# A change to a kernel

A Trainium2 kernel in Tile for eight cores. Each change is traced through the code before it is run; then its result is given, and at the end why.

## The inputs

From the reference program:

~~~python
D_MODEL = 1024
BATCH = 1
SEQ = 512
DEPTH = 1
D_RNN = 1024
RNN_BLOCKS = 4
RNN_BW = D_RNN // RNN_BLOCKS
CONV_W = 4
LRU_C = 8.0
ATT_GROUPS = ((128, 1), (512, 4), (2048, 16))
N_GROUPS = len(ATT_GROUPS)
ATT_HEADS = 8
ATT_HEAD_DIM = 64
ATT_W = ATT_HEADS * ATT_HEAD_DIM
ATT_BLOCK = 128
OFF_XR = 0
OFF_YR = OFF_XR + D_RNN
OFF_Q = OFF_YR + D_RNN
OFF_K = OFF_Q + N_GROUPS * ATT_W
OFF_V = OFF_K + N_GROUPS * ATT_W
OFF_GA = OFF_V + N_GROUPS * ATT_W
OFF_GB = OFF_GA + D_MODEL
N_IN = OFF_GB + D_MODEL
N_EXPERTS = 32
TOP_K = 4
D_FF = D_MODEL
SWIGLU_ALPHA = 1.702
SWIGLU_LIMIT = 7.0
MOE_BLOCK = 128
PLE_DIM = 256
ALPHA = (2.0 * DEPTH) ** 0.25
BETA = (8.0 * DEPTH) ** -0.25
LN_EPS = 1e-5
kernel_name = 'hybrid_rglru_dilated_attn_moe_deepnorm'
_first_inputs = setup_float32
_narrow_inputs = setup_float32
~~~

The reference program's inputs, by name, type and shape, before any split over the cores:

~~~text
x: bfloat16 [1, 512, 1024]
p: bfloat16 [1, 1, 512, 256]
w_in: bfloat16 [1, 1024, 8704]
conv_w: bfloat16 [1, 4, 1024]
conv_b: bfloat16 [1, 1024]
w_rg: bfloat16 [1, 4, 256, 256]
b_rg: bfloat16 [1, 1024]
w_ig: bfloat16 [1, 4, 256, 256]
b_ig: bfloat16 [1, 1024]
lru_lambda: bfloat16 [1, 1024]
w_rnn_out: bfloat16 [1, 1024, 1024]
w_att_out: bfloat16 [1, 512, 1024]
w_out: bfloat16 [1, 1024, 1024]
ln1_g: bfloat16 [1, 1024]
ln1_b: bfloat16 [1, 1024]
w_router: bfloat16 [1, 1024, 32]
b_router: bfloat16 [1, 32]
w_gate: bfloat16 [1, 32, 1024, 1024]
b_gate: bfloat16 [1, 32, 1024]
w_up: bfloat16 [1, 32, 1024, 1024]
b_up: bfloat16 [1, 32, 1024]
w_down: bfloat16 [1, 32, 1024, 1024]
b_down: bfloat16 [1, 32, 1024]
ln2_g: bfloat16 [1, 1024]
ln2_b: bfloat16 [1, 1024]
w_ple: bfloat16 [1, 256, 1024]
w_ple_gate: bfloat16 [1, 1024, 1024]
b_ple_gate: bfloat16 [1, 1024]
ln3_g: bfloat16 [1, 1024]
ln3_b: bfloat16 [1, 1024]
~~~

## The kernel

This version passes the check below. Lines that stand in the diff are not repeated here, as marked.

~~~python
from contextlib import ExitStack
import numpy as np
import ml_dtypes
# ... lines 4 to 9 stand in the diff
AX = mybir.AxisListType
ALPHA = 2.0 ** 0.25
EPS = 1e-5
# ... lines 13 to 19 stand in the diff
def input_shard_spec():
    return {
        "p": (None, None, ALL, None),
        "conv_w": (None, None, ("core_a", "core_b")),
        "conv_b": (None, ("core_a", "core_b")),
        "w_rg": (None, ("core_a", "core_b"), None, "hbm"),
        "w_ig": (None, ("core_a", "core_b"), None, "hbm"),
        "b_rg": (None, ALL),
        "b_ig": (None, ALL),
        "lru_lambda": (None, ALL),
        "w_gate": (None, ALL, None, None),
        "w_up": (None, ALL, None, None),
        "w_down": (None, ALL, None, None),
        "b_gate": (None, ALL, None),
        "b_up": (None, ALL, None),
    }
def _constants():
    i = np.arange(128)
    cols = {}
    cols["ident"] = np.eye(128)
    cols["tri"] = (i[:, None] < i[None, :]).astype(np.float32)
    cols["ones"] = np.ones((128, 128))
    cols["iota"] = np.tile(i[None, :], (128, 1))
    sel = np.zeros((128, 4, 64))
    for b in range(4):
        for a in range(16):
            sel[a::16, b, b * 16 + a] = 1.0
    cols["sel"] = sel.reshape(128, 256)
    cols["pair"] = 0.5 * (i[:, None] % 64 == i[None, :] % 64)
    causal = i[:, None] >= i[None, :]
    cols["m2"] = np.where(causal & ((i[:, None] - i[None, :]) % 4 == 0), 0.0, NEG)
    return cols
def kernel(tc, ins, outs):
    nc = tc.nc
    pid = nc.partition_id()
    cols = _constants()
    offs, pos = {}, 0
    for k_, v_ in cols.items():
        offs[k_] = (pos, v_.shape[1])
        pos += v_.shape[1]
    table = nc.inline_tensor(np.concatenate(list(cols.values()), 1).astype(ml_dtypes.bfloat16))
    with ExitStack() as es:
        cp = es.enter_context(tc.tile_pool(name="cp", bufs=1))
        wp = es.enter_context(tc.tile_pool(name="wp", bufs=WBUFS))
        ex = es.enter_context(tc.tile_pool(name="ex", bufs=1))
        mix = tc.tile_pool(name="mix", bufs=1)
        mx = mix.__enter__()
        ps = tc.tile_pool(name="ps", bufs=4, space=bass.MemoryType.PSUM)
        pp = ps.__enter__()
        def c(name):
            o, n = offs[name]
            return consts[:, o:o + n]
        def f2k(name):
            return mx.tile([128, 512], F32, name=name, tag="f2k", bufs=6)
        def mmt():
            return pp.tile([128, 512], F32, name="mm")
        def tpt():
            return pp.tile([128, 1024], BF, name="tp", tag="mm")
        consts = cp.tile([128, pos], BF, name="consts")
        ident = consts[:, 0:128]
        xs = [mx.tile([128, 1024], BF, name=f"xs{r}", tag="f2k", bufs=6) for r in range(4)]
        x_v = ins["x"][0].rearrange("(i r) d -> i r d", r=4)
        w_in = ins["w_in"][0]
# ... lines 83 to 89 stand in the diff
        for r in range(4):
            nc.sync.dma_start(out=xs[r][:], in_=x_v[:, r, :])
        nc.scalar.dma_start(out=vrow[64:72, :], in_=ins["conv_w"][0].rearrange("k (h p) -> (k h) p", p=128))
        nc.scalar.dma_start(out=vrow[72:74, :], in_=ins["conv_b"][:, :].rearrange("o (h p) -> (o h) p", p=128))
        nc.scalar.dma_start(out=vrow[74:75, :], in_=ins["b_rg"][:, :])
        nc.scalar.dma_start(out=vrow[75:76, :], in_=ins["b_ig"][:, :])
        nc.scalar.dma_start(out=vrow[76:77, :], in_=ins["lru_lambda"][:, :])
# ... lines 97 to 105 stand in the diff
        wga = mx.tile([128, 8, 128], BF, name="wga")
        wgb = mx.tile([128, 8, 128], BF, name="wgb")
        wrg = mx.tile([128, 2, 128], BF, name="wrg")
        wig = mx.tile([128, 2, 128], BF, name="wig")
        load_cols(wxr, (pid // 2) * 256, 256, nc.sync)
        for g in range(2):
            load_cols(wq01[:, :, g * 64:(g + 1) * 64], OFF_Q + g * 512 + pid * 64, 64, nc.sync)
        for g in range(2):
            load_cols(wk01[:, :, g * 64:(g + 1) * 64], OFF_K + g * 512 + pid * 64, 64, nc.sync)
        nc.scalar.dma_start(out=wrg[:], in_=ins["w_rg"][0, 0].rearrange("(k p) c -> p k c", p=128))
        nc.scalar.dma_start(out=wig[:], in_=ins["w_ig"][0, 0].rearrange("(k p) c -> p k c", p=128))
        load_cols(wq2[:], OFF_Q + 2 * 512 + pid * 64, 64, nc.sync)
        load_cols(wk2[:], OFF_K + 2 * 512 + pid * 64, 64, nc.sync)
        nc.scalar.dma_start(out=consts[:, 128:], in_=table[:, 128:])
        for g in range(3):
            load_cols(wv[:, :, g * 64:(g + 1) * 64], OFF_V + g * 512 + pid * 64, 64, nc.sync)
        load_cols(wyr, OFF_YR + pid * 128, 128, nc.sync)
        load_cols(wga, OFF_GA + pid * 128, 128, nc.sync)
        load_cols(wgb, OFF_GB + pid * 128, 128, nc.sync)
        flight = []
        def piece(dst, src):
            d = nc.sync.dma_start(out=dst, in_=src)
            if len(flight) >= INFLIGHT:
                tc.add_manual_dep(d.ins, flight[-INFLIGHT].ins.name,
# ... lines 130 to 143 stand in the diff
        xr = mx.tile([128, 2, 515], BF, name="xr")
        k0 = mx.tile([128, 512], BF, name="k0")
        k1 = mx.tile([128, 512], BF, name="k1")
        nc.vector.memset(xr[:, :, 0:3], 0.0)
        nc.vector.memset(k0[64:128, :], 0.0)
        nc.vector.memset(k1[0:64, :], 0.0)
        m0 = mx.tile([128, 4, 512], BF, name="m0")
        m1 = mx.tile([128, 128], BF, name="m1")
        nc.gpsimd.memset(m0[:], 0.0)
        nc.gpsimd.memset(m1[:], 0.0)
        fill = nc.gpsimd.to_reg(NEG)
        for r in range(4):
            mv_ = m0[:, r, :].rearrange("p (r j) -> p r j", r=4)
            nc.gpsimd.affine_select(mv_, mv_, [[-1, 4], [-4, 128]], ALU.is_ge, fill, base=r, channel_multiplier=4)
            nc.gpsimd.affine_select(mv_, mv_, [[1, 4], [4, 128]], ALU.is_ge, fill, base=128 - r, channel_multiplier=-4)
        nc.gpsimd.affine_select(m1[:], m1[:], [[-1, 128]], ALU.is_ge, fill, base=0, channel_multiplier=1)
# ... lines 160 to 172 stand in the diff
        nc.gpsimd.dma_start(out=br[:], in_=ins["b_router"][:, :])
        mhalf = ex.tile([128, 1], F32, name="mhalf")
        nc.vector.memset(mhalf[:], -0.5)
        quarter = mx.tile([128, 1], F32, name="quarter")
# ... lines 177 to 183 stand in the diff
        diag = mx.tile([128, 8, 128], BF, name="diag")
        xT = mx.tile([128, 8, 512], BF, name="xT")
        xc = mx.tile([128, 2, 512], BF, name="xc")
        qA = mx.tile([128, 512], BF, name="qA")
# ... lines 188 to 203 stand in the diff
            nc.tensor.matmul(pw[:], lhsT=warm[:, 0:128], rhs=warm[:], start=True, stop=True)
        for r in range(4):
            tp = tpt()
            for k in range(8):
                nc.tensor.transpose(tp[:, k * 128:(k + 1) * 128], xs[r][:, k * 128:(k + 1) * 128], ident)
            for h, cp_ in ((0, nc.vector.tensor_copy), (1, nc.scalar.copy)):
                cp_(xT[:, h * 4:(h + 1) * 4, :].rearrange("p k (i r) -> p k r i", r=4)[:, :, r, :],
                    tp[:, h * 512:(h + 1) * 512].rearrange("p (k i) -> p k i", k=4))
        tp = tpt()
        nc.tensor.transpose(tp[:, 0:128], vrow[:], ident)
        nc.vector.tensor_copy(vec[:], tp[:, 0:77])
        lam = vec[:, 76:77]
        nc.scalar.activation(sm[:, 0:1], lam, ACT.Abs)
        nc.scalar.activation(sm[:, 1:2], sm[:, 0:1], ACT.Exp, scale=-1.0)
        nc.scalar.activation(sm[:, 2:3], sm[:, 1:2], ACT.Ln, bias=1.0)
        nc.vector.tensor_scalar(sm[:, 3:4], lam, -1.0, 0.0, ALU.mult, ALU.max)
        nc.vector.tensor_add(sm[:, 4:5], sm[:, 2:3], sm[:, 3:4])
        nc.vector.tensor_scalar(sm[:, 5:6], sm[:, 4:5], -4.0, None, ALU.mult)
        nc.vector.tensor_scalar(sm[:, 6:8], vec[:, 74:76], 0.5, None, ALU.mult)
        for q in range(8):
            nc.vector.tensor_scalar(diag[:, q, :], ident, vec[:, 64 + q:65 + q], None, ALU.mult)
        for h in range(2):
            pz = mmt()
            zmm(pz[:], wxr[:, :, h * 128:(h + 1) * 128])
            nc.scalar.copy(xr[:, h, 3:515], pz[:])
        pz = mmt()
        zmm(pz[:], wq01)
        nc.vector.tensor_copy(qA[:], pz[:])
        for h in range(2):
            pz = mmt()
            for k in range(4):
                nc.tensor.matmul(pz[:], lhsT=diag[:, 2 * k + h, :], rhs=xr[:, h, k:k + 512], start=(k == 0), stop=(k == 3))
            nc.scalar.activation(xc[:, h, :], pz[:], ACT.Identity, bias=vec[:, 72 + h:73 + h])
        pz = mmt()
        zmm(pz[:], wk01)
        nc.vector.tensor_copy(k0[0:64, :], pz[0:64, :])
        nc.vector.tensor_copy(k1[64:128, :], pz[64:128, :])
        th = []
        for i, w in enumerate((wrg, wig)):
            pz = mmt()
            for h in range(2):
                nc.tensor.matmul(pz[:], lhsT=w[:, h, :], rhs=xc[:, h, :], start=(h == 0), stop=(h == 1))
            t_ = f2k(f"th{i}")
            nc.scalar.activation(t_[:], pz[:], ACT.Tanh, bias=sm[:, 6 + i:7 + i], scale=0.5)
            th.append(t_)
        a_t, bx = th
        nc.scalar.activation(a_t[:], a_t[:], ACT.Exp, bias=sm[:, 5:6], scale=sm[:, 5:6])
        a2 = f2k("a2")
        nc.vector.tensor_mul(a2[:], a_t[:], a_t[:])
        nc.vector.scalar_tensor_tensor(bx[:], bx[:], 1.0, xc[:, bass.ds(pid % 2, 1), :].rearrange("p o t -> p (o t)"),
                                       ALU.add, ALU.mult)
        nc.scalar.activation(a2[:], a2[:], ACT.Sqrt, bias=quarter[:], scale=-0.25)
        pz = mmt()
        zmm(pz[0:64, :], wq2)
        nc.vector.tensor_copy(qC[:], pz[0:64, :])
        pz = mmt()
        zmm(pz[0:64, :], wk2)
        nc.vector.tensor_copy(k2[:], pz[0:64, :])
        sc = {}
        def scores(r):
            s = sc[r] = pp.tile([128, 1024], F32, name="s", bufs=2)
            nc.tensor.matmul(s[:, 0:512], lhsT=ident, rhs=m0[:, r, :], start=True, stop=False)
            nc.tensor.matmul(s[:, 0:512], lhsT=dil(qA[:], r), rhs=k0[:].rearrange("p (j r) -> p r j", r=4), start=False, stop=True)
            nc.tensor.matmul(s[:, 512:640], lhsT=ident, rhs=m1[:], start=True, stop=False)
            nc.tensor.matmul(s[:, 512:640], lhsT=dil(qA[:], r), rhs=dil(k1[:], r), start=False, stop=True)
            nc.tensor.matmul(s[:, 640:768], lhsT=ident, rhs=c("m2"), start=True, stop=False)
            nc.tensor.matmul(s[:, 640:768], lhsT=dil(qC[:], r), rhs=dil(k2[:], r), start=False, stop=True)
# ... lines 271 to 277 stand in the diff
            sc[r] = pe
        def attend(r):
            pe = sc[r]
# ... lines 281 to 287 stand in the diff
                lv = vv[:, j, 0:64] if j < 4 else vv[:, r, (j - 3) * 64:(j - 2) * 64]
                nc.tensor.matmul(po[0:64, 0:128], lhsT=lv, rhs=pt[:, j * 128:(j + 1) * 128], start=(j == 0), stop=(j == 5))
            nc.vector.tensor_copy(oT_v[:, r, :], po[0:64, 0:128])
        def merge_gate(i, w):
            pz = mmt()
            zmm(pz[:], w)
            nc.scalar.activation(sg[:, i, :], pz[:], ACT.Tanh, scale=0.5)
            nc.vector.tensor_scalar(sg[:, i, :], sg[:, i, :], 0.5, 0.5, ALU.mult, ALU.add)
        scores(0)
        scores(1)
        nc.vector.tensor_mul(bx[:], bx[:], a2[:])
        hh = f2k("hh")
        nc.vector.tensor_tensor_scan(hh[:], a_t[:], bx[:], 0.0, ALU.mult, ALU.add)
        for h in range(2):
            pz = mmt()
            for r2 in range(2):
                for k in range(8):
                    nc.tensor.matmul(pz[:, r2 * 192:(r2 + 1) * 192], lhsT=dil(xT[:, k, :], 2 * h + r2), rhs=wv[:, k, :],
                                     start=(k == 0), stop=(k == 7))
            nc.scalar.copy(vv[:, 2 * h:2 * h + 2, :].rearrange("p r d -> p (r d)"), pz[:, 0:384])
        pz = mmt()
        zmm(pz[:], wyr)
        yr = f2k("yr")
        y2 = f2k("y2")
        G0 = 0.7978845608028654
        nc.scalar.copy(yr[:], pz[:])
        nc.scalar.activation(y2[:], pz[:], ACT.Square)
        attend(0)
        scores(2)
        nc.vector.tensor_scalar(y2[:], y2[:], 0.044715 * G0, G0, ALU.mult, ALU.add)
        nc.vector.tensor_mul(y2[:], y2[:], yr[:])
        nc.scalar.activation(y2[:], y2[:], ACT.Tanh)
        nc.vector.scalar_tensor_tensor(y2[:], y2[:], 1.0, yr[:], ALU.add, ALU.mult)
        nc.vector.scalar_tensor_tensor(hp[:], y2[:], 0.5, hh[:], ALU.mult, ALU.mult)
        merge_gate(0, wga)
        attend(1)
        scores(3)
# ... lines 325 to 333 stand in the diff
            i0 = cc.remote_dma_broadcast_einops(g_all[:, 0], sg[:, 0, :], remote_sem=cc.sems[0], rearrange=a2a)
            i1 = cc.remote_dma_broadcast_einops(g_all[:, 1], sg[:, 1, :], remote_sem=cc.sems[1], rearrange=a2a)
            i3 = cc.remote_dma_broadcast_einops(o_all[:], oT[:], remote_sem=cc.sems[3],
                                                rearrange="R (b a) (S t) -> S (R a) b t", sizes={"a": 16})
            cc.wait_inc(cc.sems[0], i0, acquire=[g_all[:, 0]])
            cc.wait_inc(cc.sems[1], i1, acquire=[g_all[:, 1]])
            cc.wait_inc(cc.sems[2], i2, acquire=[h_all[:]])
            cc.wait_inc(cc.sems[3], i3, acquire=[o_all[:]])
# ... lines 342 to 355 stand in the diff
        nc.vector.tensor_mul(t2[:], yb[:], g_all[:, 1].rearrange("p r t -> p (r t)"))
        nc.vector.tensor_add(mg[:].rearrange("p r t -> p (r t)"), t1[:], t2[:])
        pair = ex.tile([128, 128], F32, name="pair")
        nc.vector.tensor_copy(pair[:], c("pair"))
# ... lines 360 to 366 stand in the diff
            nc.vector.bn_stats(bs[:], res[:])
            mv = ex.tile([128, 8], F32, name="mv", bufs=2)
            nc.vector.bn_aggr(mv[:, 0:2], bs[:])
            nc.vector.tensor_scalar(mv[:, 1:2], mv[:, 1:2], EPS, None, ALU.add)
            nc.tensor.matmul(pq[:, 0:2], lhsT=pair[:], rhs=mv[:, 0:2], start=True, stop=True)
            nc.vector.tensor_copy(mv[:, 2:4], pq[:, 0:2])
            nc.vector.tensor_sub(mv[:, 4:5], mv[:, 0:1], mv[:, 2:3])
            nc.vector.scalar_tensor_tensor(mv[:, 5:6], mv[:, 4:5], mv[:, 4:5], mv[:, 3:4], ALU.mult, ALU.add)
            nc.gpsimd.tensor_tensor(mv[:, 6:7], mv[:, 5:6], mhalf[:], ALU.pow)
            nc.vector.scalar_tensor_tensor(res[:], res[:], mv[:, 2:3], gb[0][:], ALU.subtract, ALU.mult)
            for o in outs_:
# ... lines 378 to 389 stand in the diff
        ps2 = tc.tile_pool(name="ps2", bufs=4, space=bass.MemoryType.PSUM, reuse_waits="tile")
        pp = ps2.__enter__()
        def mm2():
            return pp.tile([128, 512], F32, name="mm")
        def tp2():
            return pp.tile([128, 1024], BF, name="tp", bufs=2)
        x_all = mo.tile([128, 8, 512], BF, name="x_all", tag="land")
        x1l = mo.tile([128, 512], BF, name="x1l")
        nc.vector.tensor_sub(x1l[:], x1[:], x1h[:])
        G = mo.tile([64, 32], BF, name="G")
        G_all = mo.tile([128, 4, 32], BF, name="G_all")
        ccx = tc.collective(replica_groups=GROUPS, shared_outs=[x_all[:], G_all[:]], sems=2)
        cc = ccx.__enter__()
        ix = cc.remote_dma_broadcast_einops(x_all[:], x1h[:], remote_sem=cc.sems[0],
                                            repeat="R (c a) f -> S (R a) c f", sizes={"a": 16})
        xhT = mo.tile([128, 2, 512], BF, name="xhT")
        for i, xx in enumerate((x1h, x1l)):
            tp = tp2()
            for j in range(4):
                nc.tensor.transpose(tp[:, j * 128:(j + 1) * 128], xx[:, j * 128:(j + 1) * 128], ident)
            (nc.vector.tensor_copy if i else nc.scalar.copy)(xhT[:, i, :], tp[:, 0:512])
        pl = mm2()
        nc.tensor.matmul(pl[0:64, 0:32], lhsT=c("ones")[0:1, 0:64], rhs=br[:], start=True, stop=False)
        for i in range(2):
            for j in range(4):
                for q in range(2):
                    nc.tensor.matmul(pl[0:64, 0:32], lhsT=xhT[:, i, j * 128 + q * 64:j * 128 + (q + 1) * 64],
                                     rhs=wr[:, q * 4 + j, :], start=False, stop=(i == 1 and j == 3 and q == 1))
        lg = mo.tile([64, 32], F32, name="lg")
        nc.vector.tensor_copy(lg[:], pl[0:64, 0:32])
        top = mo.tile([64, 8], F32, name="top")
        nc.vector.max(top[:], lg[:])
        msk = mo.tile([64, 32], F32, name="msk")
        nc.vector.tensor_scalar(msk[:], lg[:], top[:, 3:4], None, ALU.is_ge)
        rs = mo.tile([64, 4], F32, name="rs")
        nc.vector.tensor_scalar(rs[:, 0:1], top[:, 0:1], -1.0, None, ALU.mult)
        nc.scalar.activation(lg[:], lg[:], ACT.Exp, bias=rs[:, 0:1])
        nc.vector.tensor_mul(lg[:], lg[:], msk[:])
# ... lines 428 to 438 stand in the diff
        nc.gpsimd.dma_start(out=bd[:], in_=ins["b_down"][0])
        bpg = mo.tile([1, 1024], BF, name="bpg")
# ... lines 441 to 448 stand in the diff
        nc.vector.tensor_scalar(mk[:], Gl[:], 0.0, None, ALU.is_gt)
        pc = mm2()
        for b in range(4):
# ... lines 452 to 499 stand in the diff
                nc.vector.tensor_scalar(ub[:], ub[:], -7.0, 7.0, ALU.max, ALU.min)
# ... lines 501 to 526 stand in the diff
            for q in range(2):
# ... lines 528 to 540 stand in the diff
            nc.tensor.matmul(ph[q * 64:(q + 1) * 64, :], lhsT=GT[:], rhs=bd[:, q * 512:(q + 1) * 512], start=True, stop=False)
        for q in range(2):
            for b in range(4):
                nc.tensor.matmul(ph[q * 64:(q + 1) * 64, :], lhsT=c("sel")[:, b * 64:(b + 1) * 64],
                                 rhs=p_all[:, b, q * 512:(q + 1) * 512], start=False, stop=(b == 3))
        nc.vector.scalar_tensor_tensor(r2[:], x1[:], ALPHA, ph[:], ALU.mult, ALU.add)
        x2 = mo.tile([128, 512], F32, name="x2")
        x2h = mo.tile([128, 512], BF, name="x2h")
        layer_norm(pp, mm2(), r2, ln2, [x2h, x2])
        x2T = mo.tile([128, 4, 128], BF, name="x2T")
        tp = tp2()
        for j in range(4):
            nc.tensor.transpose(tp[:, j * 128:(j + 1) * 128], x2h[:, j * 128:(j + 1) * 128], ident)
        nc.vector.tensor_copy(x2T[:].rearrange("p k t -> p (k t)"), tp[:, 0:512])
        r3 = ex.tile([128, 512], F32, name="res", bufs=2)
        ph = mm2()
# ... lines 557 to 563 stand in the diff
        nc.vector.scalar_tensor_tensor(r3[:], x2[:], ALPHA, tt[:], ALU.mult, ALU.add)
        xo = mo.tile([128, 512], BF, name="xo")
        layer_norm(pp, mm2(), r3, ln3, [xo])
        every = mo.tile([128, 8, 512], BF, name="every", tag="land")
        with tc.collective(replica_groups=GROUPS, shared_outs=[every[:]], sems=1) as cc:
            inc = cc.remote_dma_broadcast_einops(every[:], xo[:], remote_sem=cc.sems[0],
                                                 repeat="R (c a) f -> S (R a) c f", sizes={"a": 16})
            cc.wait_inc(cc.sems[0], inc, acquire=[every[:]])
        o_v = outs[0][0].rearrange("(r b a) d -> b r a d", r=8, b=4)
# ... lines 573 to 576 stand in the diff
~~~

## The check

Each version is built for the chip and then run in the instruction-level simulator with its race detector on. The run must end, and the outputs must be finite and agree with the reference within bounds. A version can fail by a data race, a semaphore race, a deadlock, NaN or inf, wrong values, a read of memory that it has not written, or a refusal by the build. The simulator fills memory that was never written with NaN and refuses most reads of bytes that still belong to an earlier tile. Tile gives a tile its slot at its first write; tiles of one tag take their slots in the order in which the code first writes them, while other ready work may be reordered; a deadlock over slots is found when the kernel is built.

## Change 1, to the kernel above

~~~diff
--- before.py
+++ after.py
@@ -4,6 +4,7 @@
 import concourse.bass as bass
 from concourse import mybir
 BF = mybir.dt.bfloat16
+I32 = mybir.dt.int32
 F32 = mybir.dt.float32
 ACT = mybir.ActivationFunctionType
 ALU = mybir.AluOpType
@@ -13,7 +14,7 @@
 GROUPS = [list(range(8))]
 NEG = -1.0e30
 OFF_YR, OFF_Q, OFF_K, OFF_V, OFF_GA, OFF_GB = 1024, 2048, 3584, 5120, 6656, 7680
-WBUFS = 7
+WBUFS = 16
 INFLIGHT = 3
 NWARM = 10
 ALL = ("core_a", "core_b", "hbm")
@@ -83,7 +84,7 @@
         def load_cols(dst, off, n, eng):
             eng.dma_start(out=dst, in_=w_in[:, bass.ds(off, n)].rearrange("(k p) c -> p k c", p=128))
         vrow = mx.tile([128, 128], BF, name="vrow")
-        warm = mx.tile([128, 512], BF, name="warm")
+        warm = mx.tile([128, 512], BF, name="warm", tag="f2k", bufs=6)
         nc.vector.memset(warm[:], 0.0)
         nc.vector.memset(vrow[:], 0.0)
         nc.scalar.dma_start(out=ident, in_=table[:, 0:128])
@@ -97,9 +98,9 @@
         nc.scalar.dma_start(out=vrow[0:32, :], in_=ins["b_gate"][0].rearrange("e (j p) -> (e j) p", p=128))
         nc.scalar.dma_start(out=vrow[32:64, :], in_=ins["b_up"][0].rearrange("e (j p) -> (e j) p", p=128))
         wxr = mx.tile([128, 8, 256], BF, name="wxr")
-        wyr = mx.tile([128, 8, 128], BF, name="wyr")
-        wq01 = mx.tile([128, 8, 128], BF, name="wq01")
-        wk01 = mx.tile([128, 8, 128], BF, name="wk01")
+        wq01 = mx.tile([128, 8, 128], BF, name="wq01", tag="wz", bufs=3)
+        wk01 = mx.tile([128, 8, 128], BF, name="wk01", tag="wz", bufs=3)
+        wyr = mx.tile([128, 8, 128], BF, name="wyr", tag="wz", bufs=3)
         wq2 = mx.tile([128, 8, 64], BF, name="wq2")
         wk2 = mx.tile([128, 8, 64], BF, name="wk2")
         wv = mx.tile([128, 8, 192], BF, name="wv")
@@ -130,14 +131,18 @@
                                   mybir.DependencyInfo(mybir.DependencyClass.Sync, mybir.DependencyReason.DATA),
                                   reason="bulk loads in flight")
             flight.append(d)
+        def half(src, q):
+            w = wp.tile([128, 8, 512], BF, name="w")
+            v = src[:, q * 512:(q + 1) * 512].rearrange("(k p) n -> p k n", p=128)
+            for k in range(0, 8, 4):
+                piece(w[:, k:k + 4, :], v[:, k:k + 4, :])
+            return w
         def big(src):
-            w = wp.tile([128, 8, 1024], BF, name="w")
-            v = src.rearrange("(k p) n -> p k n", p=128)
-            for k in range(0, 8, 2):
-                piece(w[:, k:k + 2, :], v[:, k:k + 2, :])
-            return w
+            return [half(src, q) for q in range(2)]
+        def cols_of(w, k, j):
+            return w[j // 4][:, k, (j % 4) * 128:(j % 4 + 1) * 128]
         w_rnn = big(ins["w_rnn_out"][0])
-        w_att = wp.tile([128, 8, 1024], BF, name="w")
+        w_att = wp.tile([128, 4, 1024], BF, name="w")
         for b in range(4):
             piece(w_att[:, b, :], ins["w_att_out"][0].rearrange("(r b a) n -> b r a n", r=8, b=4)[b])
         w_out = big(ins["w_out"][0])
@@ -160,13 +165,13 @@
         def own_tokens(dst, src, eng):
             for q in range(2):
                 eng.dma_start(out=dst[q * 64:(q + 1) * 64, :], in_=src[:, q * 512:(q + 1) * 512])
-        x_own = ex.tile([128, 512], BF, name="x_own")
+        x_own = mx.tile([128, 512], BF, name="x_own")
         own_tokens(x_own, ins["x"][0, bass.ds(pid * 64, 64), :], nc.gpsimd)
         def vec_rows(pool, nm):
             tl = pool.tile([128, 512], BF, name=nm)
             own_tokens(tl, ins[nm][:, :].to_broadcast([64, 1024]), nc.gpsimd)
             return tl
-        ln1 = (vec_rows(ex, "ln1_g"), vec_rows(ex, "ln1_b"))
+        ln1 = (vec_rows(mx, "ln1_g"), vec_rows(mx, "ln1_b"))
         wr = ex.tile([128, 8, 32], BF, name="wr")
         nc.gpsimd.dma_start(out=wr[:], in_=ins["w_router"][0].rearrange("(k p) e -> p k e", p=128))
         br = ex.tile([1, 32], BF, name="br")
@@ -177,7 +182,14 @@
         nc.vector.memset(quarter[:], 0.25)
         ew = []
         for e in range(4):
-            ew.append((big(ins["w_gate"][0, e]), big(ins["w_up"][0, e]), big(ins["w_down"][0, e])))
+            g_, u_, d_ = (ins[n][0, e] for n in ("w_gate", "w_up", "w_down"))
+            ge = [half(g_, 0), None]
+            ue = [half(u_, 0), None]
+            ge[1] = half(g_, 1)
+            ue[1] = half(u_, 1)
+            ew.append((ge, ue, big(d_)))
+        wple = wp.tile([128, 2, 1024], BF, name="w")
+        piece(wple[:], ins["w_ple"][0].rearrange("(k p) n -> p k n", p=128))
         wpg = big(ins["w_ple_gate"][0])
         vec = ex.tile([128, 77], F32, name="vec")
         sm = mx.tile([128, 8], F32, name="sm")
@@ -188,16 +200,16 @@
         qC = mx.tile([64, 512], BF, name="qC")
         k2 = mx.tile([64, 512], BF, name="k2")
         vv = mx.tile([128, 4, 192], BF, name="vv")
-        sg = ex.tile([128, 2, 512], BF, name="sg")
-        hp = ex.tile([128, 512], BF, name="hp")
-        oT = ex.tile([64, 512], BF, name="oT")
+        sg = mx.tile([128, 2, 512], BF, name="sg")
+        hp = mx.tile([128, 512], BF, name="hp")
+        oT = mx.tile([64, 512], BF, name="oT")
         oT_v = oT[:].rearrange("p (i r) -> p r i", r=4)
         def dil(tl, r):
             return tl.rearrange("p (i r) -> p r i", r=4)[:, r, :]
         def zmm(out, wt):
             for k in range(8):
                 nc.tensor.matmul(out, lhsT=wt[:, k, :], rhs=xT[:, k, :], start=(k == 0), stop=(k == 7))
-        front = tc.manual_schedule(engines={mybir.EngineType.PE})
+        front = tc.manual_schedule(engines={mybir.EngineType.PE, mybir.EngineType.Pool})
         front.__enter__()
         pw = mmt()
         for i in range(NWARM):
@@ -271,7 +283,7 @@
             st = mx.tile([128, 4], F32, name="st", bufs=2)
             nc.vector.tensor_reduce(st[:, 0:1], s[:, 0:768], AX.X, ALU.max)
             nc.vector.tensor_scalar(st[:, 1:2], st[:, 0:1], -0.125, None, ALU.mult)
-            pe = mx.tile([128, 768], BF, name="pe", bufs=2)
+            pe = mx.tile([128, 768], BF, name="pe", tag="wz", bufs=3)
             nc.scalar.activation(pe[:], s[:, 0:768], ACT.Exp, bias=st[:, 1:2], scale=0.125, accum_out=st[:, 2:3])
             nc.vector.reciprocal(st[:, 3:4], st[:, 2:3])
             nc.vector.tensor_scalar(pe[:], pe[:], st[:, 3:4], None, ALU.mult)
@@ -281,7 +293,7 @@
             tp = tpt()
             for j in range(6):
                 nc.tensor.transpose(tp[:, j * 128:(j + 1) * 128], pe[:, j * 128:(j + 1) * 128], ident)
-            pt = mx.tile([128, 768], BF, name="pt", bufs=2)
+            pt = mx.tile([128, 768], BF, name="pt", tag="wz", bufs=3)
             nc.scalar.copy(pt[:], tp[:, 0:768])
             po = mmt()
             for j in range(6):
@@ -325,9 +337,9 @@
         merge_gate(1, wgb)
         attend(2)
         attend(3)
-        g_all = ex.tile([128, 2, 8, 64], BF, name="g_all")
-        h_all = ex.tile([128, 8, 64], BF, name="h_all")
-        o_all = ex.tile([128, 4, 64], BF, name="o_all")
+        g_all = mx.tile([128, 2, 8, 64], BF, name="g_all")
+        h_all = mx.tile([128, 8, 64], BF, name="h_all")
+        o_all = mx.tile([128, 4, 64], BF, name="o_all")
         with tc.collective(replica_groups=GROUPS, shared_outs=[g_all[:], h_all[:], o_all[:]], sems=4) as cc:
             a2a = "R p (S t) -> S p R t"
             i2 = cc.remote_dma_broadcast_einops(h_all[:], hp[:], remote_sem=cc.sems[2], rearrange=a2a)
@@ -342,14 +354,14 @@
         ya = mmt()
         for j in range(8):
             for k in range(8):
-                nc.tensor.matmul(ya[:, j * 64:(j + 1) * 64], lhsT=w_rnn[:, k, j * 128:(j + 1) * 128], rhs=h_all[:, k, :],
+                nc.tensor.matmul(ya[:, j * 64:(j + 1) * 64], lhsT=cols_of(w_rnn, k, j), rhs=h_all[:, k, :],
                                  start=(k == 0), stop=(k == 7))
         yb = mmt()
         for j in range(8):
             for k in range(4):
                 nc.tensor.matmul(yb[:, j * 64:(j + 1) * 64], lhsT=w_att[:, k, j * 128:(j + 1) * 128], rhs=o_all[:, k, :],
                                  start=(k == 0), stop=(k == 3))
-        mg = ex.tile([128, 8, 64], BF, name="mg")
+        mg = mx.tile([128, 8, 64], BF, name="mg")
         t1 = f2k("t1")
         t2 = f2k("t2")
         nc.vector.tensor_mul(t1[:], ya[:], g_all[:, 0].rearrange("p r t -> p (r t)"))
@@ -360,7 +372,7 @@
         def by_halves(out, lhs_of, w, n=8, first=True):
             for k in range(n):
                 for q in range(2):
-                    nc.tensor.matmul(out[q * 64:(q + 1) * 64, :], lhsT=lhs_of(k), rhs=w[:, k, q * 512:(q + 1) * 512],
+                    nc.tensor.matmul(out[q * 64:(q + 1) * 64, :], lhsT=lhs_of(k), rhs=w(k, q),
                                      start=(first and k == 0), stop=(k == n - 1))
         def layer_norm(pool, pq, res, gb, outs_):
             bs = ex.tile([128, 6], F32, name="bs", bufs=2)
@@ -378,12 +390,11 @@
                 nc.vector.scalar_tensor_tensor(o[:], res[:], mv[:, 6:7], gb[1][:], ALU.mult, ALU.add)
         r1 = ex.tile([128, 512], F32, name="res", bufs=2)
         ph = mmt()
-        by_halves(ph, lambda k: mg[:, k, :], w_out)
+        by_halves(ph, lambda k: mg[:, k, :], lambda k, q: w_out[q][:, k, :])
         nc.vector.scalar_tensor_tensor(r1[:], x_own[:], ALPHA, ph[:], ALU.mult, ALU.add)
         x1 = ex.tile([128, 512], F32, name="x1")
         x1h = ex.tile([128, 512], BF, name="x1h")
         layer_norm(pp, mmt(), r1, ln1, [x1h, x1])
-        front.__exit__(None, None, None)
         ps.__exit__(None, None, None)
         mix.__exit__(None, None, None)
         mo = es.enter_context(tc.tile_pool(name="mo", bufs=1, reuse_waits="tile"))
@@ -428,11 +439,11 @@
         nc.vector.tensor_reduce(rs[:, 1:2], lg[:], AX.X, ALU.add)
         nc.vector.reciprocal(rs[:, 2:3], rs[:, 1:2])
         nc.vector.tensor_scalar(G[:], lg[:], rs[:, 2:3], None, ALU.mult)
+        for i in range(4):
+            z = mm2()
+            nc.scalar.mul(z[:], consts[:, 0:512], 0.0)
         ig = cc.remote_dma_broadcast_einops(G_all[:], G[:], remote_sem=cc.sems[1],
                                             repeat="R (b a) f -> S (R a) b f", sizes={"a": 16})
-        cc.wait_inc(cc.sems[0], ix, acquire=[x_all[:]])
-        cc.wait_inc(cc.sems[1], ig, acquire=[G_all[:]])
-        ccx.__exit__(None, None, None)
         ln2 = (vec_rows(mo, "ln2_g"), vec_rows(mo, "ln2_b"))
         ln3 = (vec_rows(mo, "ln3_g"), vec_rows(mo, "ln3_b"))
         bd = mo.tile([32, 1024], BF, name="bd")
@@ -441,8 +452,13 @@
         nc.gpsimd.dma_start(out=bpg[:], in_=ins["b_ple_gate"][:, :])
         p_own = mo.tile([64, 256], BF, name="p_own")
         nc.gpsimd.dma_start(out=p_own[:], in_=ins["p"][0, 0])
-        wple = mo.tile([128, 2, 1024], BF, name="wple")
-        nc.gpsimd.dma_start(out=wple[:], in_=ins["w_ple"][0].rearrange("(k p) n -> p k n", p=128))
+        cc.wait_inc(cc.sems[0], ix, acquire=[x_all[:]])
+        cc.wait_inc(cc.sems[1], ig, acquire=[G_all[:]])
+        ccx.__exit__(None, None, None)
+        GT = mo.tile([32, 64], BF, name="GT")
+        tp = tp2()
+        nc.tensor.transpose(tp[0:32, 0:64], G[:], ident[0:64, 0:64])
+        nc.vector.tensor_copy(GT[:], tp[0:32, 0:64])
         Gl = mo.tile([128, 4, 4], F32, name="Gl")
         nc.vector.tensor_copy(Gl[:], G_all[:, :, bass.ds(pid * 4, 4)])
         mk = mo.tile([128, 4, 4], BF, name="mk")
@@ -452,48 +468,55 @@
             for b2 in range(b):
                 nc.tensor.matmul(pc[:, b * 4:(b + 1) * 4], lhsT=c("ones"), rhs=mk[:, b2, :], start=(b2 == 0), stop=False)
             nc.tensor.matmul(pc[:, b * 4:(b + 1) * 4], lhsT=c("tri"), rhs=mk[:, b, :], start=(b == 0), stop=True)
+        for b in range(4):
+            nc.tensor.matmul(pc[:, 16:20], lhsT=c("ones"), rhs=mk[:, b, :], start=(b == 0), stop=(b == 3))
         tg = mo.tile([128, 4, 4], F32, name="tg")
         nc.vector.scalar_tensor_tensor(tg[:].rearrange("p b e -> p (b e)"), pc[:, 0:16], 1.0,
                                        mk[:].rearrange("p b e -> p (b e)"), ALU.add, ALU.mult)
         nc.vector.tensor_scalar(tg[:], tg[:], -1.0, None, ALU.add)
-        Sel = mo.tile([128, 4, 4, 128], BF, name="Sel")
-        SelG = mo.tile([128, 4, 4, 128], BF, name="SelG")
-        for b in range(4):
-            for e in range(4):
-                nc.vector.tensor_scalar(Sel[:, b, e, :], c("iota"), tg[:, b, e:e + 1], None, ALU.is_equal)
+        cnt = mo.tile([1, 4], I32, name="cnt")
+        nc.vector.tensor_scalar(cnt[:], pc[0:1, 16:20], 1.0, 128.0, ALU.max, ALU.min)
         Gh = mo.tile([128, 4, 4], F32, name="Gh")
         nc.vector.tensor_scalar(Gh[:], Gl[:], 0.5, None, ALU.mult)
-        xg = mo.tile([128, 8, 512], BF, name="xg", tag="xgp")
-        for k in range(8):
-            pg = mm2()
+        def dyn_mm(e, out, lhsT, rhs, start, stop):
+            sr, move = width[e]
+            m = nc.tensor.matmul(out.shape_from_register(sr), lhsT=lhsT, rhs=rhs.shape_from_register(sr), start=start, stop=stop)
+            tc.add_manual_dep(m.ins, move.ins.name,
+                              mybir.DependencyInfo(mybir.DependencyClass.NoSync, mybir.DependencyReason.SCHED_ONLY),
+                              reason="shape register")
+        def static_mm(e, out, lhsT, rhs, start, stop):
+            nc.tensor.matmul(out, lhsT=lhsT, rhs=rhs, start=start, stop=stop)
+        def slots(e):
+            s0 = mo.tile([128, 4, 128], BF, name="Sel", bufs=2)
+            s1 = mo.tile([128, 4, 128], BF, name="SelG", bufs=2)
             for b in range(4):
-                nc.tensor.matmul(pg[:], lhsT=x_all[:, (k // 4) * 4 + b, (k % 4) * 128:(k % 4 + 1) * 128],
-                                 rhs=Sel[:, b].rearrange("p e s -> p (e s)"), start=(b == 0), stop=(b == 3))
-            (nc.vector.tensor_copy if k % 2 else nc.scalar.copy)(xg[:, k, :], pg[:])
-        for b in range(4):
-            for e in range(4):
-                nc.vector.tensor_scalar(SelG[:, b, e, :], c("iota"), tg[:, b, e:e + 1], Gh[:, b, e:e + 1], ALU.is_equal, ALU.mult)
-        GTe = mo.tile([128, 4, 4, 128], BF, name="GTe")
-        ys = mo.tile([128, 4, 1024], BF, name="ys")
-        GT = mo.tile([32, 64], BF, name="GT")
-        tp = tp2()
-        nc.tensor.transpose(tp[0:32, 0:64], G[:], ident[0:64, 0:64])
-        nc.vector.tensor_copy(GT[:], tp[0:32, 0:64])
-        for e in range(4):
-            wg_, wu_, wd_ = ew[e]
+                nc.vector.tensor_scalar(s0[:, b, :], c("iota"), tg[:, b, e:e + 1], None, ALU.is_equal)
+            for b in range(4):
+                nc.vector.tensor_scalar(s1[:, b, :], c("iota"), tg[:, b, e:e + 1], Gh[:, b, e:e + 1], ALU.is_equal, ALU.mult)
+            return s0, s1
+        def gather(e, s0, mm_):
+            xg = mo.tile([128, 8, 128], BF, name="xg", bufs=2)
+            for q in range(2):
+                pg = mm2()
+                for k4 in range(4):
+                    for b in range(4):
+                        mm_(e, pg[:, k4 * 128:(k4 + 1) * 128], x_all[:, q * 4 + b, k4 * 128:(k4 + 1) * 128], s0[:, b, :],
+                            b == 0, b == 3)
+                (nc.vector.tensor_copy if q else nc.scalar.copy)(xg[:, q * 4:(q + 1) * 4, :].rearrange("p k s -> p (k s)"), pg[:])
+            return xg
+        def gate_up(e, xg):
             hT = mo.tile([128, 8, 128], BF, name="hT", bufs=2)
             for q in range(2):
                 pg, pu = mm2(), mm2()
                 gb = mo.tile([128, 512], BF, name="gb", bufs=2)
                 ub = mo.tile([128, 512], BF, name="ub", bufs=2)
-                for (pt_, w, sb, vo) in ((pg, wg_, gb, 0), (pu, wu_, ub, 32)):
+                for (pt_, w, sb, vo) in ((pg, ew[e][0][q], gb, 0), (pu, ew[e][1][q], ub, 32)):
                     for j4 in range(4):
                         j = q * 4 + j4
+                        js = slice(j4 * 128, (j4 + 1) * 128)
                         for k in range(8):
-                            nc.tensor.matmul(pt_[:, j4 * 128:(j4 + 1) * 128], lhsT=w[:, k, j * 128:(j + 1) * 128],
-                                             rhs=xg[:, k, e * 128:(e + 1) * 128], start=(k == 0), stop=(k == 7))
-                        nc.scalar.activation(sb[:, j4 * 128:(j4 + 1) * 128], pt_[:, j4 * 128:(j4 + 1) * 128], ACT.Identity,
-                                             bias=vec[:, vo + e * 8 + j:vo + e * 8 + j + 1])
+                            dyn_mm(e, pt_[:, js], w[:, k, js], xg[:, k, :], k == 0, k == 7)
+                        nc.scalar.activation(sb[:, js], pt_[:, js], ACT.Identity, bias=vec[:, vo + e * 8 + j:vo + e * 8 + j + 1])
                 nc.vector.tensor_scalar(gb[:], gb[:], 7.0, None, ALU.min)
                 tt = mo.tile([128, 512], BF, name="tt", bufs=2)
                 nc.scalar.activation(tt[:], gb[:], ACT.Tanh, scale=0.851)
@@ -501,26 +524,51 @@
                 nc.vector.scalar_tensor_tensor(tt[:], tt[:], 1.0, gb[:], ALU.add, ALU.mult)
                 nc.vector.scalar_tensor_tensor(hT[:, q * 4:(q + 1) * 4, :].rearrange("p j s -> p (j s)"), ub[:], 1.0, tt[:],
                                                ALU.add, ALU.mult)
-            py = pp.tile([128, 1024], F32, name="py", bufs=1)
+            return hT
+        def down(e, hT):
+            ys = mo.tile([128, 1024], BF, name="ys", bufs=3)
             for q in range(2):
+                py = pp.tile([128, 512], F32, name="py", bufs=2)
                 for j in range(8):
-                    nc.tensor.matmul(py[:, q * 512:(q + 1) * 512], lhsT=hT[:, j, :], rhs=wd_[:, j, q * 512:(q + 1) * 512],
-                                     start=(j == 0), stop=(j == 7))
-                (nc.vector.tensor_copy if q else nc.scalar.copy)(ys[:, e, q * 512:(q + 1) * 512], py[:, q * 512:(q + 1) * 512])
+                    nc.tensor.matmul(py[:], lhsT=hT[:, j, :], rhs=ew[e][2][q][:, j, :], start=(j == 0), stop=(j == 7))
+                (nc.vector.tensor_copy if q else nc.scalar.copy)(ys[:, q * 512:(q + 1) * 512], py[:])
+            return ys
+        def gates_T(s1):
+            g = mo.tile([128, 4, 128], BF, name="GTe", bufs=4)
             tp = tp2()
             for b in range(4):
-                nc.tensor.transpose(tp[:, b * 128:(b + 1) * 128], SelG[:, b, e, :], ident)
-            nc.vector.tensor_copy(GTe[:, e].rearrange("p b t -> p (b t)"), tp[:, 0:512])
+                nc.tensor.transpose(tp[:, b * 128:(b + 1) * 128], s1[:, b, :], ident)
+            nc.vector.tensor_copy(g[:].rearrange("p b t -> p (b t)"), tp[:, 0:512])
+            return g
+        part = mo.tile([128, 4, 1024], BF, name="part")
+        s0, s1 = slots(0)
+        xg = gather(0, s0, static_mm)
+        width = []
+        for e in range(4):
+            n = nc.tensor.value_load(cnt[0:1, e:e + 1], min_val=1, max_val=128)
+            sr = nc.tensor.shape_register(e)
+            width.append((sr, nc.tensor.move_shape([sr], [[(1, n)]])))
+        ys, GTe = [], []
+        for e in range(4):
+            hT = gate_up(e, xg)
+            GTe.append(gates_T(s1))
+            if e < 3:
+                s0, s1 = slots(e + 1)
+                xg = gather(e + 1, s0, dyn_mm)
+            ys.append(down(e, hT))
+            if e == 2:
+                for q in range(2):
+                    for b in range(4):
+                        po = mm2()
+                        for i in range(3):
+                            nc.tensor.matmul(po[:], lhsT=GTe[i][:, b, :], rhs=ys[i][:, q * 512:(q + 1) * 512],
+                                             start=(i == 0), stop=(i == 2))
+                        (nc.vector.tensor_copy if b % 2 else nc.scalar.copy)(part[:, b, q * 512:(q + 1) * 512], po[:])
         pT = mo.tile([128, 2, 64], BF, name="pT")
         tp = tp2()
         for k in range(2):
             nc.tensor.transpose(tp[:, k * 64:(k + 1) * 64], p_own[:, k * 128:(k + 1) * 128], ident[0:64, 0:64])
         nc.vector.tensor_copy(pT[:].rearrange("p k t -> p (k t)"), tp[:, 0:128])
-        ple = mo.tile([128, 512], F32, name="ple")
-        pq = mm2()
-        by_halves(pq, lambda k: pT[:, k, :], wple, n=2)
-        nc.vector.tensor_scalar(ple[:], pq[:], 0.5, None, ALU.mult)
-        part = mo.tile([128, 4, 1024], BF, name="part", tag="xgp")
         p_all = mo.tile([128, 4, 1024], BF, name="p_all", tag="land")
         with tc.collective(replica_groups=GROUPS, shared_outs=[p_all[:]], sems=2) as cc:
             incs = []
@@ -528,13 +576,20 @@
                 sl = slice(q * 512, (q + 1) * 512)
                 for b in range(4):
                     po = mm2()
-                    for e in range(4):
-                        nc.tensor.matmul(po[:], lhsT=GTe[:, e, b, :], rhs=ys[:, e, sl], start=(e == 0), stop=(e == 3))
-                    (nc.vector.tensor_copy if b % 2 else nc.scalar.copy)(part[:, b, sl], po[:])
+                    nc.tensor.matmul(po[:], lhsT=GTe[3][:, b, :], rhs=ys[3][:, sl], start=True, stop=(b % 2 == 1))
+                    if b % 2:
+                        nc.vector.tensor_add(part[:, b, sl], po[:], part[:, b, sl])
+                    else:
+                        nc.tensor.matmul(po[:], lhsT=ident, rhs=part[:, b, sl], start=False, stop=True)
+                        nc.scalar.copy(part[:, b, sl], po[:])
                 incs.append(cc.remote_dma_broadcast_einops(p_all[:, :, sl], part[:, :, sl], remote_sem=cc.sems[q],
                                                            rearrange="R (S a) b f -> S (R a) b f"))
             for q in range(2):
                 cc.wait_inc(cc.sems[q], incs[q], acquire=[p_all[:, :, q * 512:(q + 1) * 512]])
+        ple = mo.tile([128, 512], F32, name="ple")
+        pq = mm2()
+        by_halves(pq, lambda k: pT[:, k, :], lambda k, q: wple[:, k, q * 512:(q + 1) * 512], n=2)
+        nc.vector.tensor_scalar(ple[:], pq[:], 0.5, None, ALU.mult)
         r2 = ex.tile([128, 512], F32, name="res", bufs=2)
         ph = mm2()
         for q in range(2):
@@ -557,7 +612,7 @@
         for q in range(2):
             nc.tensor.matmul(ph[q * 64:(q + 1) * 64, :], lhsT=c("ones")[0:1, 0:64], rhs=bpg[:, q * 512:(q + 1) * 512],
                              start=True, stop=False)
-        by_halves(ph, lambda k: x2T[:, k % 4, (k // 4) * 64:(k // 4 + 1) * 64], wpg, first=False)
+        by_halves(ph, lambda k: x2T[:, k % 4, (k // 4) * 64:(k // 4 + 1) * 64], lambda k, q: wpg[q][:, k, :], first=False)
         tt = mo.tile([128, 512], F32, name="tg3")
         nc.scalar.activation(tt[:], ph[:], ACT.Tanh, scale=0.5)
         nc.vector.scalar_tensor_tensor(tt[:], tt[:], 1.0, ple[:], ALU.add, ALU.mult)
@@ -573,4 +628,5 @@
         for b in range(4):
             for q in range(2):
                 (nc.sync if b % 2 else nc.scalar).dma_start(out=o_v[b][:, :, q * 512:(q + 1) * 512], in_=every[:, q * 4 + b, :])
+        front.__exit__(None, None, None)
         ps2.__exit__(None, None, None)
~~~

### Trace

1. The diff, in order.
 - `I32` is added, and `WBUFS` goes 7 to 16.
 - `warm` joins tag `f2k`. `wq01`, `wk01`, `wyr`, `pe` and `pt` share tag `wz`, 3 slots.
 - Weights become 8192-byte halves, and `w_att` becomes [128,4,1024]. `wple` moves into `wp`.
 - `x_own`, `ln1`, `sg`, `hp`, `oT`, `g_all`, `h_all`, `o_all` and `mg` move from `ex` to `mx`.
 - `manual_schedule` gains Pool and now runs to the end of the kernel.
 - Four `z` tiles are zeroed by ScalarE, and the collective waits move below the `ln2`/`ln3`/`bd` loads.
 - Counts go to `cnt`, and matmuls take a width from a register.
 - Gather is per expert, and `py` becomes 2 x 1 bank.
 - Experts 0..2 are pre-summed in `part`, and `ple` moves after the collective.

2. SBUF space in the first phase, in bytes.
 - `consts` is 1024 bf16 columns, 2048. `wp` is 16 x 8192 = 131072.
 - `mx` weights and staging: f2k 12288, vrow 256, wxr 4096, wz 6144, wq2+wk2 2048, wv 3072, wga+wgb 4096, wrg+wig 1024.
 - `mx` front tensors: xr 2080, k0+k1 2048, m0 4096, m1 256, quarter 32, diag 2048, xT 8192, xc 2048, qA 1024, qC+k2 2048, vv 1536, st 64, sm 32.
 - `mx` moved tiles: sg 2048, hp 1024, oT 1024, x_own 1024, ln1 2048, g_all 2048, h_all 1024, o_all 512, mg 1024.
 - The `mx` total is 70304.
 - `ex`: wr 512, br 64, mhalf 32, vec 320, pair 512, bs 64, mv 64, res 4096, x1 2048, x1h 1024 = 8736.
 - The sum is 212160. The Trainium skill's SBUF page gives 224 KiB less 16 KiB of descriptor scratch, about 208 KiB. It fits by roughly 700 bytes.

3. SBUF space in the second phase. 2048 + 131072 + 8736 leaves about 71 thousand for `mo`. The large items are land 8192, part 8192, ys 6144, GTe 4096, Sel+SelG 4096, xg 4096, hT 4096 and gb/ub/tt 6144. With the rest the total is about 67.4 thousand bytes, so some 3.7 thousand remain. PSUM: mm 4, tp 2 and py 2 banks make 8.

4. Tag `wz`: can three slots cycle? `wq01`, `wk01` and `wyr` take the slots at their loads. `pe0` needs `wq01` free, and `zmm(pz[:], wq01)` stands earlier on PE. `pe1` follows `wk01` likewise. `pt0` in `attend(0)` needs `wyr`, and `zmm(pz[:], wyr)` precedes `attend(0)`. `pe2` takes `pe0`'s slot after its transposes. In `attend(1)` the live tiles are `pe1`, `pe2` and the finished `pt0`, so `pt1` has a slot. At `attend(2)`, `pe2`, `pe3` and a consumed `pt1` give `pt2` a slot. `attend(3)` repeats that. No cycle.

5. Tag `f2k`: `warm` is written first, then four `xs`, leaving one slot for `th0`. `th1` waits for the warm matmuls or the transposes, both earlier on PE. Even a_t, bx, a2, hh, yr, y2 all live together would be 6, the number of slots. `t1` and `t2` come after `hp` is formed. Closed.

6. `wp` slots. Load order: w_rnn 2, w_att 1, w_out 2, then per expert g0,u0,g1,u1,d0,d1, then wple and wpg 2; 32 tiles. Tile 17 (d1 of expert 1) waits for the first half of `w_rnn`, read in `ya`. Use order is `gate_up` with q=0 taking g0 and u0, q=1 taking g1 and u1, then `down`: the load order. `wple` is tile 30 and needs tile 14, a gate half of expert 1. The last tile needs tile 16. Each release precedes its user in PE order, and nothing on PE before those releases needs the later loads. No deadlock.

7. Indices of the halves. `cols_of(w,k,7)` is `w[1][:, k, 384:512]`, columns 896..1023, as before. `half(src,q)` holds columns q*512 onward, matching j = q*4+j4 in `gate_up`. `by_halves` passes `w_out[q][:, k, :]`, 512 wide. `w_att` keeps b 0..3 full width. Correct.

8. Sources sent remotely now lie in `mx`, whose bytes `mo` reuses. Could a `mo` tile overwrite `hp` while its send still reads? `wait_inc(cc.sems[2], i2, ...)` shows arrivals into this core, not that its own reads ended. The sends are traced accesses of `hp[:]`, `sg` and `oT[:]`, so the release depends on them, and with `reuse_waits="tile"` each `mo` tile waits for the users of its own bytes. The send's completion handling is inside the collective call and not printed. A residual doubt stays; no printed line breaks the order.

9. Pool in program order. After `front`, Pool work is the collectives, the `pow` of each layer norm and small loads. First collective: sends, then waits; the `pow` of `r1` comes after, and it needs `mg`, which needs those receives. Second: send `ix`, send `ig`, loads, waits, exit; neither send needs what the waits give. Third: sends of `part`, then waits. On every core sends precede waits, so no ring of cores forms.

10. Counts. `pc[:, 16:20]` sums `mk` over four blocks, the expert's token count in every row. Successive `start=True` groups clear bits of the whole bank, but each group is finished before the next starts and columns are disjoint, so the data stands. `cnt` reads one row of PSUM on VectorE and writes int32 to SBUF, in 1..128. `value_load` reads `cnt[0:1, e:e+1]` on PE after that. Every `dyn_mm` follows its `move_shape` by program order and a manual edge.

11. Widths. `out.shape_from_register(sr)` and `rhs.shape_from_register(sr)` are both 1-D, step 1, n columns of 128. Ranks are 0..n-1 by the strict `tri`, so all used slots are computed, provided n is at most 128; larger counts were cut at 128 by `iota` before too.

12. Unwritten columns. With a typical n near 64 (512*4/32), `nc.scalar.activation(sb[:, js], pt_[:, js], ...)` reads 128 columns while PE wrote n. The rest holds what the slot held. Is it NaN? `nc.scalar.mul(z[:], consts[:, 0:512], 0.0)` writes finite zeros through four `mm` tiles, and later contents are finite partial products. Even if two `z` took one slot, the banks held finite front results if the `mm` slots map to the same banks.

13. Does that garbage reach a result? `gb` is capped at 7, `ub` at +-7; a very negative `gb` meets tanh+1 = 0. So `hT` is finite and `ys` rows past n are finite. `GTe` rows past n are zero because `iota` matches no `tg`. The product is 0.

14. Could the read itself be refused, since those bytes were last written under `z` or another `mm` tile? If ownership is kept per byte by actual writes, this is a refused read at the first `gate_up`. If the tile owns its slot once first written, or the declared 128-wide pattern counts, it is accepted. The printed lines do not decide; the `z` fill shows the need for filled bytes was considered. This remains the main risk.

15. Output sums. For e=3, b even adds `part` by an `ident` matmul in the open group and ScalarE copies; b odd uses `tensor_add` with one PSUM input, which the Trainium skill's PSUM page permits. At e==2 three `ys` are live in three slots; `down(3)` follows their last read. `GTe` has 4 slots. `ple` is written before `tt` uses it. `GT` is transposed before `bd` is used.

16. Weighing. Space closes by roughly 700 bytes, slots and collectives make progress, indices agree. Riskiest access: the 128-wide read of a register-width matmul output, closed for finiteness by the `z` writes and for values by zero `GTe` rows; a refused stale read ranks first among possible faults, a race on reused send sources second. The forecast is a pass, with doubt on step 14.

Verdict before the run: it passes the check (chance of passing: 60 in 100).

### Result

The version read memory that it had not written, or went out of bounds.

~~~text
concourse.bass_interp.WorkerFailure: Worker process crashed during simulation: 1 (exit code 1), 2 (exit code 1), 3 (exit code 1), 4 (exit code 1), 5 (exit code 1), 6 (exit code 1), 7 (exit code 1), 8 (exit code 1)
Worker 1 raised RuntimeError: Attempt to read data for psum tensor mm_1049 (id: 49) accessed memory that's potentially conflicting with
- mm_899 (line 404, id: 44)
(The other workers' errors are in this exception's `raised`, and on stderr.)
~~~

## Trying a fix

Step 14's refused read. By tile order, `mm_1049` (id 49) is likely `gate_up`'s first `pg`, and `mm_899` (line 404, id 44) the fourth `z`. Each narrow output needs a full-width fill under its own tile; `gather` with `dyn_mm` has the same slip.

~~~diff
--- before.py
+++ after.py
@@ -440,7 +440,4 @@
         nc.vector.reciprocal(rs[:, 2:3], rs[:, 1:2])
         nc.vector.tensor_scalar(G[:], lg[:], rs[:, 2:3], None, ALU.mult)
-        for i in range(4):
-            z = mm2()
-            nc.scalar.mul(z[:], consts[:, 0:512], 0.0)
         ig = cc.remote_dma_broadcast_einops(G_all[:], G[:], remote_sem=cc.sems[1],
                                             repeat="R (b a) f -> S (R a) b f", sizes={"a": 16})
@@ -499,4 +496,5 @@
             for q in range(2):
                 pg = mm2()
+                nc.vector.memset(pg[:], 0.0)
                 for k4 in range(4):
                     for b in range(4):
@@ -509,4 +507,6 @@
             for q in range(2):
                 pg, pu = mm2(), mm2()
+                nc.vector.memset(pg[:], 0.0)
+                nc.vector.memset(pu[:], 0.0)
                 gb = mo.tile([128, 512], BF, name="gb", bufs=2)
                 ub = mo.tile([128, 512], BF, name="ub", bufs=2)
~~~

Every byte that the 128-wide reads touch now belongs to the current tile. `start=True` clears bits and no data, so the zeros past n stay, and `xg` is zero there. Space and bank counts do not change. The new risk is the order of VectorE fill, PE write and slot release, which Tile tracks as ordinary accesses. Later faults in the register widths or the reused send sources may have been hidden by the early stop; they carry most of the doubt. Chance of passing: 74 in 100.

The patched version passed the check.

The run confirms that filling each narrow output's own tile clears the refusal; the patched version was not run on a chip. It cures the refused read and keeps the register widths. Each expert gains six VectorE fills that its matmuls wait for. The two before static `gather(0)` are unneeded. The `gather` hunk and the dropped `z` were not tested alone. Making only the first matmul of each sum full-width is another place to mend (not run).

## Why change 1 failed

The rule comes from the check: a read through one PSUM tile is refused on bytes that still belong to an earlier one. Before the change, each gather and gate or up matmul wrote the full declared width that its reader took, so each tile owned the bytes read from it. After it, `dyn_mm` writes only n columns of each 128, while the bias activation in `gate_up` and the copy in `gather` still read all 128.

On a chip the failing version would read finite leftovers, and the zero rows of `GTe` cancel them, so only the checker objects (not run).

The trace in hindsight. Step 14 went wrong. It found the exact read, then left it as "The printed lines do not decide" and took the `z` fill as a sign that the need had been provided for. The check's own text says the simulator "refuses most reads of bytes that still belong to an earlier tile". With `return pp.tile([128, 512], F32, name="mm")`, each fill is a different tile from the matmul output. Step 12's typical n near 64 makes unwritten columns ordinary.

Step 12 showed that the bytes are finite, which answers the NaN question and not the ownership question.

Step 9 treated the collective waits as Pool work. By default `cc.wait_inc` executes nothing; it makes this core's later accesses to the `acquire` buffers wait. The step's conclusion stands without that.

Step 8's doubt about reused send sources concerns lines that the patched version keeps, and that version passed.

To carry over. When a tile is read wider than it was written, as when a matmul's output width comes from a register and the following read covers the full declared width, check that the unwritten columns were written earlier through the same tile object, since a zero fill through another tile of the tag does not transfer ownership to the reading tile.
